# A change to a kernel

A Trainium2 kernel in raw Bass. Each change is traced through the code before it is run; then its result is given, and at the end why.

## The inputs

From the reference program:

~~~python
D_MODEL = 1024
BATCH = 1
SEQ = 512
DEPTH = 2
CTX_LEN = 256
GRID_W = 64
N_EVEN = (DEPTH + 1) // 2
N_ODD = DEPTH // 2
EPS = 1e-6
D_FOURIER = D_MODEL // 2
N_FOURIER_GROUPS = 4
FOURIER_GROUP_DIM = D_FOURIER // N_FOURIER_GROUPS
D_HYENA = D_MODEL // 2
HYENA_EMB_DIM = 33
HYENA_BANDS = (HYENA_EMB_DIM - 1) // 2
HYENA_FILTER_WIDTH = 64
HYENA_TARGET = 1e-2
HYENA_FAST_DECAY_PCT = 0.3
HYENA_SLOW_DECAY_PCT = 1.5
HYENA_MIN_DECAY = math.log(HYENA_TARGET) / HYENA_FAST_DECAY_PCT
HYENA_MAX_DECAY = math.log(HYENA_TARGET) / HYENA_SLOW_DECAY_PCT
MLA_HEADS = 16
Q_LORA_RANK = 256
KV_LORA_RANK = 128
QK_NOPE_DIM = 64
QK_ROPE_DIM = 32
V_HEAD_DIM = 64
QK_HEAD_DIM = QK_NOPE_DIM + QK_ROPE_DIM
ROPE_THETA = 10000.0
Q_BLOCK = 128
D_FF = 2816
N_MEM = 256
DA_HEADS = 4
DA_HEAD_DIM = 64
DA_V_DIM = 2 * DA_HEAD_DIM
DA_WIDTH = DA_HEADS * DA_V_DIM
HG_HEADS = 4
HG_DK = 128
HG_DV = 128
HG_WIDTH = HG_HEADS * HG_DV
HG_CHUNK = 64
HG_MIN_FORGET = 1e-20
MX_HEADS = 4
CONV_W = 3
def setup_inputs(seed=0):
    out = dict(first_inputs(seed))
    for name, value in second_inputs(seed + 1).items():
        if name != "x":
            out[name + "_2"] = value
    return out
def setup_inputs(seed=0):
    import zlib
    import numpy as np
    out = dict(_drawn_inputs(seed))
    spreads = {}
    factors = {'ctx': 3.252,
     'norm1': 7.996,
     'norm2': 33.733,
     'b_mod': 3.244,
     'ffn_conv_b': 64.0,
     'hy_conv_b': 8.0,
     'hy_filt_b1': 8.0,
     'hy_filt_b2': 8.0,
     'hy_filt_b3': 8.0,
     'hy_freq': 8.0,
     'mla_q_a_norm': 63.108,
     'mla_kv_a_norm': 64.0,
     'mla_q_norm': 58.258,
     'mla_k_norm': 64.0,
     'da_lambda_2': 3.129,
     'da_norm_g_2': 33.149,
     'hg_lb_fwd_2': 8.0,
     'hg_lb_bwd_2': 8.0,
     'hg_norm_g_2': 29.293,
     'conv_b_2': 6.651,
     'mem_2': 4.727,
     'w_mem_kv_2': 4.661}
    for name, (base, spread) in spreads.items():
        noise = np.random.default_rng([zlib.crc32(name.encode()), seed]).standard_normal(out[name].shape)
        drawn = base * np.exp(spread * noise) if base else spread * noise
        out[name] = __import__('jax').numpy.asarray(drawn.astype(out[name].dtype))
    for name, factor in factors.items():
        out[name] = (out[name] * factor).astype(out[name].dtype)
    return out
~~~

## The kernel

This version passes the check below. Parts that the changes do not touch are left out, as marked.

~~~python
import math
from contextlib import ExitStack
from functools import partial
from itertools import chain, count
import numpy as np
import concourse.bass as bass
from concourse import mybir
ALU = mybir.AluOpType
ACT = mybir.ActivationFunctionType
AX = mybir.AxisListType.X
F32 = mybir.dt.float32
F32R = mybir.dt.float32r
I32 = mybir.dt.int32
U8 = mybir.dt.uint8
D = 1024
S = 512
SC = 256
DFF = 2816
FT = DFF // 128
EPS = 1e-6
LN_EPS = 1e-5
GUESS = 1597463007.0
ALPHA = 4.0 ** 0.25
SLOTS = 9
SPLITS = 3
SLOT = 1024
NT = 8
ARENA = 27200
PCOLS = {}
_at = 0
for _n, _w in [("c", 8), ("c_ctx", 8), ("norm1", 16), ("norm2", 16), ("b_mod", 96), ("ffn_conv_w", 132),
               ("ffn_conv_b", 44), ("hy_conv_w", 36), ("hy_conv_b", 12), ("hy_bias", 4),
               ("mla_q_a_norm", 2), ("mla_kv_a_norm", 1), ("ln_in_g_2", 8), ("ln_in_b_2", 8),
               ("hg_lb_fwd_2", 8), ("hg_lb_bwd_2", 8), ("ln1_g_2", 16), ("ln1_b_2", 16),
               ("conv_w_2", 264), ("conv_b_2", 88), ("ln2_g_2", 16), ("ln2_b_2", 16),
               ("filt", 4)]:
    PCOLS[_n] = _at
    _at += _w
NP = _at
ROWS = {"mla_q_norm": 0, "mla_k_norm": 96, "da_norm_g_2": 192, "hg_norm_g_2": 448, "da_lambda_2": 704}
NROW = 1216
class Steps:
    counted = False
    def __init__(self, sem):
        self.sem, self.n, self.value = sem, 0, {}
    def up(self, *key):
        self.n += 1
        if key:
            assert Steps.counted or key not in self.value, key
            self.value[key] = self.n
        return self.sem, 1
    def at(self, *key):
        if not Steps.counted:
            return self.sem, self.value.get(key, 0)
        return self.sem, self.value[key]
    def now(self):
        return self.sem, self.n
    def mark(self, *key):
        self.value[key] = self.n
class Work:
    def __init__(self, sem, name):
        self.pe, self.v = Steps(sem(f"{name}_matmuls")), Steps(sem(f"{name}_vector"))
        self.a, self.g = Steps(sem(f"{name}_scalar")), Steps(sem(f"{name}_gpsimd"))
    def every(self):
        return [self.pe, self.v, self.a, self.g]
    def start(self):
        for s in self.every():
            s.n = 0
class Banks:
    def __init__(self):
# ... lines 71 to 81 stand in the diff
        self.former[key], self.holder[b], self.place[key] = self.holder[b], key, b
        return b
    def release(self, pool):
        for b in self.pools.pop(pool):
            self.kept.discard(b)
            self.turn.remove(b)
            self.turn.append(b)
    def take(self, *key):
        b = next(x for x in self.turn if x not in self.kept)
        self.turn.remove(b)
        self.turn.append(b)
        self.former[key], self.holder[b] = self.holder[b], key
        self.place[key] = b
        return b
    def hold(self, *key):
        b = next((x for x in self.kept if self.holder[x][0] == key[0]), None)
        if b is None:
            b = self.take(*key)
            self.kept.add(b)
            return b
        self.former[key], self.holder[b], self.place[key] = self.holder[b], key, b
        return b
    def emptied(self, key, steps, *name):
        up = steps.up(*name)
        self.empty[key] = (steps.sem, steps.n)
        return up
    def free(self, *key):
        before = self.former[key]
        if before is None:
            return None, 0
        return self.empty[before] if Steps.counted else (None, 0)
class Nothing:
    def __getattr__(self, name):
        return self
    def __call__(self, *args, **kw):
        return self
class Engine:
    def __init__(self, e):
        self.e, self.met = e, {}
    def wait_ge(self, sem, value):
        if value > self.met.get(id(sem), 0):
            self.met[id(sem)] = value
            self.e.wait_ge(sem, value)
class TensorE(Engine):
    def __init__(self, e):
        super().__init__(e)
        self.transpose = e.transpose
        self.matmul = partial(e.matmul, skip_group_check=True)
class VectorE(Engine):
    def __init__(self, e):
        super().__init__(e)
        self.tensor_tensor, self.tensor_scalar, self.tensor_copy = e.tensor_tensor, e.tensor_scalar, e.tensor_copy
        self.scalar_tensor_tensor, self.tensor_reduce = e.scalar_tensor_tensor, e.tensor_reduce
        self.reciprocal, self.memset, self.copy_predicated = e.reciprocal, e.memset, e.copy_predicated
        self.tensor_tensor_scan = e.tensor_tensor_scan
class ScalarE(Engine):
    def __init__(self, e):
        super().__init__(e)
        self.copy, self.activation, self.mul = e.copy, e.activation, e.mul
class GpSimdE(Engine):
    def __init__(self, e):
        super().__init__(e)
        self.tensor_tensor, self.tensor_copy, self.memset = e.tensor_tensor, e.tensor_copy, e.memset
class Ring:
    def __init__(self, tile, sems):
        self.tile, self.sems, self.splits = tile, sems, []
        self.order, self.place, self.freed, self.beside = [], {}, {}, {}
        self.start()
    def start(self):
        self.n, self.p, self.asked, self.cast, self.rest = 0, 0, 0, 0, 0
    def raw(self, src, n, parts=128):
        if self.n == len(self.order):
            self.order.append((src, parts, n))
        self.n += 1
        return self.n - 1
    def ask(self, upto):
        while self.asked < min(upto, len(self.splits)):
            src, n = self.splits[self.asked]
            self.place[self.asked] = self.raw(src, n)
            self.asked += 1
    def next(self):
        self.p += 1
        self.ask(self.p + SPLITS)
        return self.p - 1
    def here(self, name):
        at = self.beside.setdefault(self.n, [])
        if name not in at:
            at.append(name)
    def ap(self, r):
        src, parts, n = self.order[r]
        return self.tile[0:parts, r % SLOTS, 0:n]
    def landed(self, r):
        return self.sems[r % SLOTS], 16 * (r // SLOTS + 1)
    def frees(self, r, steps, *name):
        up = steps.up(*name)
        self.freed[r] = (steps.sem, steps.n)
        return up
    def frees_too(self, r, steps):
        self.freed[r] = (steps.sem, steps.n)
class Parts:
    def __init__(self, high, low):
        self.high, self.low = high, low
    def __call__(self, k):
        return [self.low(k)]
class Group:
    def __init__(self, key, units):
        self.key, self.units = key, units
        self.last, self.kt = units[-1][0], units[-1][2]
class Linear:
    def __init__(self, ring, name):
        self.ring, self.name, self.groups = ring, name, []
    def group(self, key, srcs):
        units = []
        for src, n, k0, k1 in srcs:
            units.append((len(self.ring.splits), k0, k1))
            self.ring.splits.append((src, n))
        self.groups.append(Group(key, units))
        return self
    def rows(self, src, n0, n1, kt, per=8, k0=0, kind="n"):
        for n in range(n0, n1):
            self.group((kind, n) if kind != "n" else n,
                       [(src[n][:, (k0 + a) * 128:(k0 + min(a + per, kt)) * 128], (min(a + per, kt) - a) * 128,
                         a, min(a + per, kt)) for a in range(0, kt, per)])
        return self
    def crossed(self, src, n, kt, per):
        units = [[] for _ in range(n)]
        for a in range(0, kt, per):
            for x in range(n):
                units[x].append((len(self.ring.splits), a, a + per))
                self.ring.splits.append((src[x][:, a * 128:(a + per) * 128], per * 128))
        self.groups += [Group(x, u) for x, u in enumerate(units)]
        return self
def last_of(gen):
    for _ in gen:
        pass
def program(nc, dr, out):
    ctx = ExitStack()
    with ctx:
        def sb(name, shape, dt=F32):
            return ctx.enter_context(nc.sbuf_tensor(name, shape, dt))
        def sem(name):
            return ctx.enter_context(nc.semaphore(name))
        X = sb("X", [128, 8, S])
        CX = sb("CX", [128, 8, SC])
        ringt = sb("ring", [128, SLOTS, SLOT])
        pv = sb("pv", [128, NP])
        rows = sb("rows", [128, NROW])
        mods = [sb("mod0", [128, 48, 2]), sb("mod1", [128, 48, 2])]
        cs = sb("cs", [128, 8, 32])
        pick = sb("pick", [128, 32])
        spare = sb("spare", [128, 1])
        sm = sb("sm", [128, 448])
        ident = sb("ident", [128, 128])
        ones = sb("ones", [128, 128])
        masks = sb("masks", [128, 5 * 128], U8)
        T = sb("T", [128, NT, 512])
        WH = sb("WH", [128, SPLITS, SLOT], F32R)
        WL = sb("WL", [128, SPLITS, SLOT], F32R)
        base = (nc.sbuf_base + 31) // 32 * 32
        slab = sb("slab", [128, ARENA + 8])
        AR = nc.alloc_sbuf_tensor_at("AR", [128, ARENA], F32, offset=base)
        FR = nc.alloc_sbuf_tensor_at("FR", [128, 12, 2, 512], F32R, offset=base)
# ... lines 244 to 249 stand in the diff
        for w_ in ("split", "mod", "norm", "lin", "filt", "four", "hyena", "ffn", "mla", "att", "turn", "da", "mem",
                   "hgrn", "start"):
            works[w_] = Work(sem, w_)
        split, mod, nm, lin, filt, four = (works[x] for x in ("split", "mod", "norm", "lin", "filt", "four"))
        hy, fw, mla, att, trn, da, mem, hg, st0 = (works[x] for x in ("hyena", "ffn", "mla", "att", "turn", "da", "mem",
                                                                     "hgrn", "start"))
        lds = {}
        for x in ("pv", "ident", "x", "cx", "rows", "masks", "pos", "invf", "z", "fw", "rope", "cond in", "cond late", "mem0", "mem1"):
            lds[x] = (sem(f"{x}_landed"), 16)
        def ps(*key):
            return PS[bank.place[key]]
        def col(name, i, parts=128):
            return pv[0:parts, PCOLS[name] + i:PCOLS[name] + i + 1]
        def buf(off, *dims):
            n = 1
            for d in dims:
                n *= d
            assert off + n <= ARENA, (off, n)
            a = AR[:, off:off + n]
            if len(dims) == 2:
                a = a.rearrange("p (a b) -> p a b", a=dims[0])
            elif len(dims) == 3:
                a = a.rearrange("p (a b c) -> p a b c", a=dims[0], b=dims[1])
            return a
        def hx(k):
            return HX[:, k, 0, :], HX[:, k, 1, :]
        def hc(k):
            return HC[:, k, 0, :], HC[:, k, 1, :]
        halves = (hx, hc)
        xs = (X, CX)
        def chunk(name, lead, c):
            return [(dr[name][lead][c][q], 1024, 2 * q, 2 * q + 2) for q in range(4)]
        def ffn_plan(name, wname, dname, i, nst):
            sizes = [6, 6, 5, 5] if nst == 2 else [11, 11]
            L = Linear(ring, name)
            L.sizes, L.bounds, L.nst, L.i = sizes, [sum(sizes[:p]) for p in range(len(sizes) + 1)], nst, i
            L.down_last = []
            up, down = dr[wname][i], dr[dname][i]
            for p in range(len(sizes)):
                L.rows(up, 2 * (L.bounds[p] + (p > 0)), 2 * L.bounds[p + 1], 8, kind="up")
                if p + 1 < len(sizes):
                    L.rows(up, 2 * L.bounds[p + 1], 2 * L.bounds[p + 1] + 2, 8, kind="up")
                L.rows(down, 0, 8, sizes[p], per=6, k0=L.bounds[p], kind=p)
                L.down_last.append(L.groups[-1].last)
            return L
        L_in = Linear(ring, "fh_in").rows(dr["fh_w_in"], 0, 2, 8)
        L_in.rows(dr["fh_w_in"], 4, 16, 8).rows(dr["fh_w_in"], 2, 4, 8)
        L_out = Linear(ring, "fh_out").rows(dr["fh_w_out"], 0, 8, 8)
        L_ffn0 = ffn_plan("ffn0", "ffn_w_up", "ffn_w_down", 0, 2)
        L_a = Linear(ring, "mla_a").rows(dr["mla_w_a"], 0, 3, 8)
        L_o = Linear(ring, "mla_o").rows(dr["mla_w_o"], 0, 8, 8)
        L_ffn1 = ffn_plan("ffn1", "ffn_w_up", "ffn_w_down", 1, 1)
        L_tok, L_mq, L_hg, L_hv, L_mix, L_ffb = [], [], [], [], [], []
        for l_ in range(2):
            t_ = Linear(ring, f"tok{l_}")
            for c_ in range(3):
                t_.group(c_, chunk("w_in_tok", l_, c_))
            L_tok.append(t_)
            L_mq.append(Linear(ring, f"mq{l_}").rows(dr["w_in_feat"][l_], 12, 16, 8))
            L_hg.append(Linear(ring, f"hg{l_}").rows(dr["w_in_feat"][l_], 0, 12, 8))
            t_ = Linear(ring, f"hv{l_}")
            for c_ in (3, 4):
                t_.group(c_, chunk("w_in_tok", l_, c_))
            L_hv.append(t_)
            L_mix.append(Linear(ring, f"mix{l_}").crossed(dr["w_out"][l_], 2, 12, 6).rows(dr["w_out"][l_], 2, 8, 12, per=6))
            L_ffb.append(ffn_plan(f"ffb{l_}", "w_up", "w_down", l_, 1))
        in_vector = {p + 2 for t_ in L_hv for g_ in t_.groups for p, _, _ in g_.units}
        def low_done(p):
            return (split.v if p in in_vector else split.g).at("low", p)
        def rest_v(dve, p):
            n, r = ring.splits[p][1], ring.place.get(p, 0)
            dve.wait_ge(*split.a.at("high", p))
            dve.tensor_tensor(WL[:, p % SPLITS, 0:n], ring.ap(r), WH[:, p % SPLITS, 0:n],
                              ALU.subtract).then_inc(*ring.frees(r, split.v, "low", p))
        def cast_to(act, upto):
            while ring.cast <= min(upto, len(ring.splits) - 1):
                p = ring.cast
                ring.cast += 1
                n = ring.splits[p][1]
                r = ring.place.get(p, 0)
# ... lines 330 to 346 left out
        def pair_pieces_pe(pe, L, ins, pair):
            opened = []
            for g in pair:
# ... lines 350 to 352 left out
                opened.append((g, streams, [bank.take(L.name, g.key, i) for i in range(len(streams))], p))
# ... lines 354 to 425 left out
        def token_tiles_pe(pe, L, g, ready):
            bs = [bank.take(L.name, g.key, t) for t in range(4)]
            bank.kept.update(bs)
            for p, k0, k1 in g.units:
                assert ring.next() == p
                pe.wait_ge(*low_done(p))
                for k in range(k0, k1):
# ... lines 433 to 446 left out
                    if k == 7:
                        bank.kept.difference_update(bs)
# ... lines 449 to 454 left out
        def row_pieces_pe(pe, c):
            b = bank.take_in("mod", "mod", c) if "mod" in bank.pools else bank.take("mod", c)
# ... lines 457 to 468 left out
        def turned_pe(pe, c, b, at):
# ... lines 470 to 473 left out
            m.then_inc(*mod.pe.up("turned", c))
        def row_a(act, c):
            act.wait_ge(*mod.pe.at("row", c, 3))
            i = PLACE[c]
            if i >= 2:
                act.wait_ge(*mod.pe.at("turned", next(x for x in PLACE if PLACE[x] == i - 2)))
            act.copy(row_of(c), ps("mod", c)[:, :]).then_inc(*bank.emptied(("mod", c), mod.a, "row", c))
        def added_v(dve, key, c, n):
            i, f = c // 12, c % 12
            at = PCOLS["b_mod"] + 48 * i + 4 * f
            dve.wait_ge(*mod.pe.at("turned", c + n - 1))
# ... lines 485 to 489 left out
        def adaln_pe(pe, chunks, apart=False):
            def turned(c):
                b = bank.take_in("mod_t", "mod_t", c) if "mod_t" in bank.pools else bank.take("mod_t", c)
# ... lines 493 to 497 left out
            for c in chunks:
# ... lines 499 to 502 left out
                if before is not None:
                    turned(before)
                before = c
                yield
            turned(before)
# ... lines 508 to 527 left out
        def columns_pe(part, skip, per):
            for _ in range(skip):
                yield
            units = COLUMNS[part]
# ... lines 532 to 546 left out
        def columns_v(dve, part, name, junk, skip, per):
# ... lines 548 to 550 left out
            units = COLUMNS[part]
# ... lines 552 to 587 left out
        def scales_v(dve, i, name, part):
            dve.wait_ge(*mod.v.now())
            for s in range(2):
                d = sm[:, 80 + 8 * s:88 + 8 * s]
                dve.scalar_tensor_tensor(d, mods[i][:, part * 8:part * 8 + 8, s], 1.0,
# ... lines 593 to 633 left out
                pool.tensor_copy(T[:, acc, 0:N], src).then_inc(*nm.g.up("add", name, k))
            else:
                pool.wait_ge(*nm.g.at("add", name, k - 1))
                pool.tensor_tensor(T[:, acc, 0:N], T[:, acc, 0:N], src, ALU.add).then_inc(*nm.g.up("add", name, k))
# ... lines 638 to 642 left out
        def whole_pe(pe, name, N, at, shared=None):
# ... lines 644 to 664 left out
        def mod_streams(name, i, part, gains):
            res = []
            for s in range(2):
                res.append(Stream(name + "xc"[s], lambda k, s=s: xs[s][:, k, :], (S, SC)[s],
                                  lambda k, s=s: sm[:, 80 + 8 * s + k:81 + 8 * s + k],
                                  lambda k, s=s: mods[i][:, part * 8 + k, s:s + 1], halves[s],
# ... lines 671 to 718 left out
        def kept_a(act, name, sts, casts):
            for j, (k, s) in enumerate(part_items(sts)):
# ... lines 721 to 724 left out
                act.activation(d, d, ACT.Identity, bias=q.bias(k)).then_inc(*nm.a.up("kept", name, k))
# ... lines 726 to 805 left out
        def residual_v(dve, L, g, n, part, layer, nst):
            for s in range(nst):
                d = xs[s][:, n, :]
                dve.wait_ge(*split.pe.at("used", g.last))
                dve.scalar_tensor_tensor(d, ps(L.name, g.key, s)[:, 0:(S, SC)[s]],
                                         mods[layer][:, part * 8 + n, s:s + 1], d, ALU.mult, ALU.add).then_inc(
# ... lines 812 to 1233 left out
        def mixer_pe(pe, side):
# ... lines 1235 to 1240 left out
            bank.claim("mod", 1)
            bank.claim("mod_t", 1)
# ... lines 1243 to 1259 left out
            bank.release("mod")
            bank.release("mod_t")
# ... lines 1262 to 1658 left out
        def turned_heads_pe(pe, n, h, x, what):
            src, ts, dst = turns(h)[x]
            b = bank.take("turn", n, h, x)
            pe.wait_ge(*bank.free("turn", n, h, x))
# ... lines 1663 to 1665 left out
            m.then_inc(*mla.pe.up("turn", n, h, x))
        def heads_evict(eng, copy, W, n, h, odd):
            for x, (src, ts, dst) in enumerate(turns(h)):
                if (3 * h + x) % 2 == odd and (n or x):
                    eng.wait_ge(*mla.pe.at("turn", n, h, x))
                    copy(dst(n % 2), ps("turn", n, h, x)[0:96, 0:len(ts) * 128]).then_inc(
                        *bank.emptied(("turn", n, h, x), W))
        def heads_a(act, n):
            for t in range(4):
                act.wait_ge(*mla.pe.at("q", n, t))
                if n:
                    act.wait_ge(*mla.pe.at("turn", n - 1, 3, 2))
# ... lines 1678 to 1683 left out
            if n >= 2:
                act.wait_ge(*att.pe.at("values", 4 * n - 5))
# ... lines 1686 to 1696 left out
            if n == 0:
                for h in range(4):
                    act.wait_ge(*mla.pe.at("turn", 0, h, 0))
                    act.copy(turns(h)[0][2](0), ps("turn", 0, h, 0)[0:96, :]).then_inc(
                        *bank.emptied(("turn", 0, h, 0), mla.a))
# ... lines 1702 to 1764 left out
            yield
            mean_v(dve, n, 3)
            yield
            mean_v(dve, n, 4)
            key_factors_v(dve, n)
            yield
            key_v(dve, n, 2)
            key_v(dve, n, 3)
            yield
            key_v(dve, n, 4)
            mla.v.mark("heads", n)
            yield
            for h in range(4):
                heads_evict(dve, dve.tensor_copy, mla.v, n, h, 0)
                mla.v.mark("made", n, h)
                yield
        def item(i):
            n, j = divmod(i, 16)
            return n, j // 8 * 2 + j // 2 % 2, j // 4 % 2 * 2 + j % 2
        def sums(i):
            return st[:, (i % 4) * 8:(i % 4) * 8 + 8]
        def factor(of, i):
            n, h, t = item(i)
            return of[:, n % 2, 4 * t + h:4 * t + h + 1]
        CUTS = ((0, 512), (512, 768))
        def lat_scores_pe(pe, i, j):
            n, h, t = item(i)
            c0, c1 = CUTS[j]
            pe.wait_ge(*mla.v.at("made", n, h))
            pe.wait_ge(*mla.a.at("made", n, h))
            b = bank.take_in(f"scores{j}", "ls", i, j)
            pe.wait_ge(*bank.free("ls", i, j))
            pe.matmul(PS[b][:, 0:c1 - c0], QT[n % 2][0:96, h, t * 128:t * 128 + 128], KT[n % 2][0:96, h, c0:c1], True,
                      True).then_inc(*att.pe.up("scores", i, j))
        def lat_max_v(dve, i):
            s8 = sums(i)
            if i >= 4:
                dve.wait_ge(*att.g.at("scaled", i - 4))
                dve.wait_ge(*att.a.at("exp", i - 4, 0))
            for j, (c0, c1) in enumerate(CUTS):
                dve.wait_ge(*att.pe.at("scores", i, j))
                dve.tensor_reduce(s8[:, j:j + 1], ps("ls", i, j)[:, 0:c1 - c0], AX, ALU.max).then_inc(*att.v.up())
            dve.wait_ge(*att.v.now())
            dve.scalar_tensor_tensor(s8[:, 2:3], s8[:, 0:1], s8[:, 1:2], factor(nrq, i), ALU.max, ALU.mult).then_inc(
                *att.v.up("max", i))
        def lat_exp_a(act, i):
            s8 = sums(i)
            act.wait_ge(*att.v.at("max", i))
            if i >= 3:
                act.wait_ge(*att.pe.at("turn", i - 3, 1))
            for j, (c0, c1) in reversed(tuple(enumerate(CUTS))):
                act.activation(Pb[i % 3][:, c0:c1], ps("ls", i, j)[:, 0:c1 - c0], ACT.Exp, bias=s8[:, 2:3],
                               scale=factor(rq, i), accum_out=s8[:, 3 + j:4 + j]).then_inc(
                    *bank.emptied(("ls", i, j), att.a, "exp", i, j))
        def lat_sum_v(dve, i):
            s8 = sums(i)
            dve.wait_ge(*att.a.at("exp", i, 0))
            dve.tensor_tensor(s8[:, 5:6], s8[:, 3:4], s8[:, 4:5], ALU.add).then_inc(*att.v.up())
            dve.wait_ge(*att.v.now())
            dve.reciprocal(s8[:, 5:6], s8[:, 5:6]).then_inc(*att.v.up("sum", i))
        def lat_scale_g(pool, i):
            pool.wait_ge(*att.v.at("sum", i))
            pool.wait_ge(*att.a.at("exp", i, 0))
            pool.tensor_tensor(Pb[i % 3], Pb[i % 3], sums(i)[:, 5:6].to_broadcast([128, 768]), ALU.mult).then_inc(
                *att.g.up("scaled", i))
        def lat_turn_pe(pe, i):
            for x in range(2):
                b = bank.take("lt", i, x)
                pe.wait_ge(*bank.free("lt", i, x))
                pe.wait_ge(*att.g.at("scaled", i))
                for o, j in enumerate(range(4 * x, 4 + 2 * x)):
                    m = pe.transpose(PS[b][:, o * 128:o * 128 + 128], Pb[i % 3][:, j * 128:j * 128 + 128], ident[:, :])
                m.then_inc(*att.pe.up("turn", i, x))
        def lat_turn_a(act, i):
            n, h, t = item(i)
            if i >= 8:
                act.wait_ge(*att.pe.at("values", i // 4 - 2))
            for x in range(2):
                act.wait_ge(*att.pe.at("turn", i, x))
                k = 4 - 2 * x
# ... lines 1845 to 1868 stand in the diff
            if q < 6:
                act.copy(OT[:, q, :], ps("lv", q)[:, :]).then_inc(*bank.emptied(("lv", q), att.a, "values", q))
            else:
                act.copy(mixed(q)[0], ps("lv", q)[:, :]).then_inc(*trn.a.up("o", q))
        def lat_high_a(act, k):
            act.wait_ge(*att.a.at("values", k))
            act.wait_ge(*mla.pe.at("turn", 3, 3, 2))
            act.wait_ge(*att.pe.at("values", 11))
            act.copy(mixed(k)[0], OT[:, k, :]).then_inc(*trn.a.up("o", k))
        def lat_low_v(dve, k):
            dve.wait_ge(*trn.a.at("o", k))
            if k < 6:
                dve.tensor_tensor(mixed(k)[1], OT[:, k, :], mixed(k)[0], ALU.subtract).then_inc(*trn.v.up("o", k))
            else:
                dve.tensor_tensor(mixed(k)[1], ps("lv", k)[:, :], mixed(k)[0], ALU.subtract).then_inc(
                    *bank.emptied(("lv", k), trn.v, "o", k))
        def latent(heads, last_mod, front, turn, back, values, high, banks=lambda: None):
            for x, _ in enumerate(heads(0)):
                if x in (7, 9, 10):
                    next(last_mod, None)
# ... lines 1889 to 1895 stand in the diff
                if i < 64:
                    front(i)
                if 0 <= i - 3 < 64:
# ... lines 1899 to 1906 stand in the diff
                    high(i - 55)
        def latent_mods_pe(pe):
            rows_pe(pe, 19)
            rows_pe(pe, 20)
            yield
            b = bank.take("mod_n", 19)
            pe.wait_ge(*bank.free("mod_n", 19))
            turned_pe(pe, 19, b, 0)
            last = row_pieces_pe(pe, 21)
            next(last)
            next(last)
            yield
            last_of(last)
            turned_pe(pe, 20, b, 8)
            turned_pe(pe, 21, b, 16)
            yield
        def latent_mods_v(dve):
            yield
            yield
            some_v(dve, 19, 3)
            yield
        def latent_mods_a(act):
            row_a(act, 19)
            row_a(act, 20)
            yield
            yield
            row_a(act, 21)
            yield
# ... lines 1935 to 1941 stand in the diff
            out = pair_pieces_pe(pe, L_o, lambda g: [(mixed, S, Parts(lambda k: trn.a.at("o", k), lambda k: trn.v.at("o", k)))], L_o.groups[:2])
# ... lines 1943 to 1954 stand in the diff
            last_of(out)
        def latent_v(dve):
            def back(i):
                if i < 64:
                    lat_max_v(dve, i)
# ... lines 1960 to 1966 stand in the diff
                    lat_low_v(dve, k - 1)
            latent(lambda n: heads_v(dve, n), latent_mods_v(dve), Nothing(), Nothing(), back, values, high)
        def latent_a(act):
            def back(i):
                if i < 64:
                    lat_exp_a(act, i)
            def high(k):
                if k < 6:
                    lat_high_a(act, k)
            latent(lambda n: heads_a(act, n), latent_mods_a(act), Nothing(), lambda i: lat_turn_a(act, i), back,
                   lambda v, part: lat_values_a(act, v, part), high)
        def latent_g(pool):
            none_ = Nothing()
            def back(i):
                if i:
                    lat_scale_g(pool, i - 1)
            latent(lambda n: heads_g(pool, n), iter(()), none_, none_, back, none_, none_)
        def mla_out_pe(pe):
            linear_pe(pe, L_o, lambda g: [(mixed, S, Parts(lambda k: trn.a.at("o", k), lambda k: trn.v.at("o", k)))], groups=L_o.groups[2:])
            norm_pe(pe, ["n3x"], 22)
        def mla_out_a(act):
            for g in L_o.groups:
                cast_to(act, g.last + 2)
                residual_a(act, L_o, g, g.key, ["n3x"])
            cast_to(act, g.last + 3)
        def mla_out_v(dve):
            for g in L_o.groups:
                residual_v(dve, L_o, g, g.key, 2, 1, 1)
        def mla_out_g(pool):
            for g in L_o.groups:
                rest_to(pool, g.last + 2)
                residual_g(pool, g.key, ["n3x"])
            rest_to(pool, g.last + 3)
        class Attention:
            def __init__(self, name, q, keys, vals, scale, o, wdt, P, PT, ready):
                self.name, self.q, self.keys, self.vals, self.scale, self.o = name, q, keys, vals, scale, o
                self.wdt, self.P, self.PT, self.ready = wdt, P, PT, ready
                self.nk = sum(x.shape[1] for x in keys(0)) // 128
            def stats(self, i):
                return st[:, (i % 4) * 8:(i % 4) * 8 + 8]
        def scores_pe(pe, A, i):
            for j, kap in enumerate(A.keys(i)):
                b = bank.take("s", A.name, i, j)
                pe.wait_ge(*bank.free("s", A.name, i, j))
                pe.wait_ge(*A.ready(i))
                pe.matmul(PS[b][:, 0:kap.shape[1]], A.q(i), kap, True, True).then_inc(*att.pe.up("scores", A.name, i, j))
        def exp_v(dve, A, i):
            s8, n = A.stats(i), len(A.keys(i))
            for j, kap in enumerate(A.keys(i)):
                dve.wait_ge(*att.pe.at("scores", A.name, i, j))
                dve.tensor_reduce(s8[:, j:j + 1], ps("s", A.name, i, j)[:, 0:kap.shape[1]], AX, ALU.max).then_inc(
                    *att.v.up())
            dve.wait_ge(*att.v.now())
            if n == 2:
                dve.tensor_scalar(s8[:, 2:3], s8[:, 0:1], s8[:, 1:2], -A.scale, ALU.max, ALU.mult).then_inc(
                    *att.v.up("max", A.name, i))
            else:
                dve.tensor_scalar(s8[:, 2:3], s8[:, 0:1], -A.scale, None, ALU.mult).then_inc(
                    *att.v.up("max", A.name, i))
        def exp_a(act, A, i):
            s8, o = A.stats(i), 0
            act.wait_ge(*att.v.at("max", A.name, i))
            if i >= 2:
                act.wait_ge(*att.pe.at("turn", A.name, i - 2, 0 if A.nk <= 4 else 1))
            for j, kap in enumerate(A.keys(i)):
                n = kap.shape[1]
                act.activation(A.P[:, i % 2, o:o + n], ps("s", A.name, i, j)[:, 0:n], ACT.Exp, bias=s8[:, 2:3],
                               scale=A.scale, accum_out=s8[:, 3 + j:4 + j]).then_inc(
                    *bank.emptied(("s", A.name, i, j), att.a, "exp", A.name, i, j))
                o += n
        def turn_pe(pe, A, i):
            for x in range(0, A.nk, 4):
                b = bank.take("t", A.name, i, x // 4)
                pe.wait_ge(*bank.free("t", A.name, i, x // 4))
                pe.wait_ge(*att.a.at("exp", A.name, i, len(A.keys(i)) - 1))
                for j in range(x, min(A.nk, x + 4)):
                    m = pe.transpose(PS[b][:, (j - x) * 128:(j - x + 1) * 128], A.P[:, i % 2, j * 128:j * 128 + 128],
                                     ident[:, :])
                m.then_inc(*att.pe.up("turn", A.name, i, x // 4))
        def turn_a(act, A, i):
            act.wait_ge(*att.pe.at("turn", A.name, i, 0))
            if i >= 2:
                act.wait_ge(*att.pe.at("values", A.name, i - 2))
            n = min(A.nk, 4) * 128
            act.copy(A.PT[:, i % 2, 0:n], ps("t", A.name, i, 0)[:, 0:n]).then_inc(
                *bank.emptied(("t", A.name, i, 0), att.a, "turn", A.name, i))
        def turn_v(dve, A, i):
            if A.nk > 4:
                dve.wait_ge(*att.pe.at("turn", A.name, i, 1))
                if i >= 2:
                    dve.wait_ge(*att.pe.at("values", A.name, i - 2))
                dve.tensor_copy(A.PT[:, i % 2, 512:A.nk * 128], ps("t", A.name, i, 1)[:, 0:A.nk * 128 - 512]).then_inc(
                    *bank.emptied(("t", A.name, i, 1), att.v, "turn", A.name, i))
        def values_pe(pe, A, i):
            b = bank.take("v", A.name, i)
            pe.wait_ge(*bank.free("v", A.name, i))
            pe.wait_ge(*att.a.at("turn", A.name, i))
            if A.nk > 4:
                pe.wait_ge(*att.v.at("turn", A.name, i))
# ... lines 2066 to 2068 left out
            m.then_inc(*att.pe.up("values", A.name, i))
        def values_v(dve, A, i):
# ... lines 2071 to 2077 left out
            dve.wait_ge(*att.pe.at("values", A.name, i))
            dve.tensor_scalar(A.o(i), ps("v", A.name, i)[:, 0:A.wdt], s8[:, 5:6], None, ALU.mult).then_inc(
                *bank.emptied(("v", A.name, i), att.v, "out", A.name, i))
        def plus_v(dve, L, g, n, first, kept):
# ... lines 2082 to 2084 left out
            if first:
                dve.wait_ge(*nm.a.at("kept", kept, n))
# ... lines 2087 to 2110 left out
        def tok_pe(pe, l, ready):
            for g in L_tok[l].groups:
                token_pe(pe, L_tok[l], g, ready)
            for h in range(4):
                for x, (src, dst) in enumerate(((qt, qT2), (kt_, kT2))):
# ... lines 2116 to 2120 left out
                    m.then_inc(*da.pe.up("turn", l, h, x))
        def tok_a(act, l):
# ... lines 2123 to 2128 left out
            for h in range(4):
                act.wait_ge(*da.pe.at("turn", l, h, 1))
                act.copy(kT2[:, h, :], ps("qk", l, h, 1)[:, :]).then_inc(
                    *bank.emptied(("qk", l, h, 1), da.a, "turned", l, h))
# ... lines 2133 to 2135 left out
        def tok_v(dve, l):
# ... lines 2137 to 2145 left out
            for h in range(4):
                dve.wait_ge(*da.pe.at("turn", l, h, 0))
                dve.tensor_copy(qT2[:, h, :], ps("qk", l, h, 0)[:, :]).then_inc(
                    *bank.emptied(("qk", l, h, 0), da.v, "turned", l, h))
# ... lines 2150 to 2165 left out
        def da_pe(pe, l, stage, i):
            h, c = i // 4, (i % 4) * 128
            if stage == 0:
                for d in range(2):
                    b = bank.take_in("ds", "ds", l, i, d)
                    pe.wait_ge(*bank.free("ds", l, i, d))
                    pe.wait_ge(*da.a.at("turned", l, 3))
                    pe.wait_ge(*da.v.at("turned", l, 3))
# ... lines 2174 to 2182 left out
            elif stage == 4:
# ... lines 2184 to 2189 left out
                m.then_inc(*da.pe.up("values", l, i))
# ... lines 2191 to 2208 left out
        def da_a(act, l, stage, i):
            s8 = st[:, (i % 4) * 8:(i % 4) * 8 + 8]
            if stage == 1:
                act.wait_ge(*da.v.at("max", l, i))
                act.wait_ge(*da.a.at("turned", l, 3))
                act.wait_ge(*da.v.at("turned", l, 3))
# ... lines 2215 to 2220 left out
            elif stage == 3:
                act.wait_ge(*da.pe.at("flip", l, i))
                if i >= 2:
                    act.wait_ge(*da.pe.at("values", l, i - 2))
                act.copy(PT2[:, i % 2, :], ps("dt", l, i)[:, :]).then_inc(
                    *bank.emptied(("dt", l, i), da.a, "flip", l, i))
            elif stage == 4:
                h = i // 4
                act.wait_ge(*da.pe.at("values", l, i))
# ... lines 2230 to 2294 left out
        def filled(l):
            turns, n, ends = [0] * 21, 0, list(range(8, 41, 8))[:5 - l]
            for t, k in enumerate(PIECES[l]):
                n += k
                while ends and n >= ends[0]:
                    turns[t + 1] += 1
                    ends.pop(0)
# ... lines 2302 to 2634 left out
        def recurrence(tiles, equal, level, far, out, finish, mix):
# ... lines 2636 to 2643 left out
            for h in range(6):
# ... lines 2645 to 2648 left out
                if 1 <= h < 5:
                    out(h - 1)
                    ends.append(finish(h - 1))
# ... lines 2652 to 2730 left out
        def mix_v(dve, l, kept):
            for k in range(8, 12):
                mix_low_v(dve, l, k)
            for g in L_mix[l].groups:
                plus_v(dve, L_mix[l], g, g.key, True, kept)
# ... lines 2736 to 2742 left out
        def ffb_v(dve, l, kept):
            def down(dve, L, g):
                plus_v(dve, L, g, g.key[1], g.key[0] == 0, kept)
# ... lines 2746 to 2753 left out
        def tensor(pe):
# ... lines 2755 to 2781 left out
            for l in range(2):
                ready = parts_done(ins_of[l].name, [ins_of[l]], 0, True)
                tok_pe(pe, l, ready)
                bank.claim("ds", 4)
                bank.claim("mq", 2)
                diff(lambda stage, i: da_pe(pe, l, stage, i), mem_pe(pe, l, ready), (4, 3, 0), PIECES[l])
                bank.release("ds")
                bank.release("mq")
                A = mem_attention(l)
                bank.claim("first", 3)
                memory(lambda stage, i: (scores_pe, Nothing(), turn_pe, values_pe)[stage](pe, A, i),
                       recur_first_pe(pe, l, ready))
                bank.release("first")
# ... lines 2795 to 2948 left out
        def sync(sp):
# ... lines 2950 to 2954 left out
            for r in range(len(ring.order) + 1):
                for name in ring.beside.get(r, ()):
# ... lines 2957 to 2971 left out
                    elif name == "mem0":
                        sp.wait_ge(*att.pe.at("values", 15))
# ... lines 2974 to 2995 left out
        for w_ in works.values():
# ... lines 2997 to 3015 left out
def constants():
# ... lines 3017 to 3027 left out
    for L in (S, SC):
# ... lines 3029 to 3032 left out
        zs.append(np.concatenate([tt[:, None], np.cos(a), -np.sin(a)], 1).T)
# ... lines 3034 to 3036 left out
        dec += list(d.reshape(L // 256, 2, 128, 512).transpose(0, 2, 1, 3).reshape(L // 256, 128, 1024))
# ... lines 3038 to 3061 left out
def kernel(**inputs):
# ... lines 3063 to 3082 left out
    for n in PCOLS:
        if n == "filt":
            z = _np.zeros((64,), _np.float32)
            cols = [a["hy_freq"][0], a["hy_filt_b1"][0], a["hy_filt_b2"][0], a["hy_filt_b3"][0]]
            pvs.append(_np.stack([_np.concatenate([v, z]) for v in cols], 1))
        else:
            pvs.append(feat(a[n].reshape(-1)))
# ... lines 3090 to 3138 left out
~~~

## The check

Each version is built for the chip and then run in the instruction-level simulator with its race detector on. The run must end, and the outputs must be finite and agree with the reference within bounds. A version can fail by a data race, a semaphore race, a deadlock, NaN or inf, wrong values, a read of memory that it has not written, or a refusal by the build. The simulator fills memory that was never written with NaN and refuses most reads of bytes that still belong to an earlier tile.

## Change 1, to the kernel above

~~~diff
--- before.py
+++ after.py
@@ -71,11 +71,23 @@
         self.empty = {}
         self.start()
     def start(self):
-        self.turn, self.holder, self.kept = list(range(8)), [None] * 8, set()
+        self.turn, self.holder, self.kept = list(range(8)), [None] * 24, set()
         self.place, self.former, self.pools = {}, {}, {}
     def claim(self, pool, n):
         self.pools[pool] = [x for x in self.turn if x not in self.kept][:n]
         self.kept.update(self.pools[pool])
+    def claim_halves(self, pool):
+        b = next(x for x in self.turn if x not in self.kept)
+        self.kept.add(b)
+        self.pools[pool] = [8 + 2 * b, 9 + 2 * b]
+        self.holder[8 + 2 * b] = self.holder[9 + 2 * b] = self.holder[b]
+    def release_halves(self, pool):
+        last = self.pools.pop(pool)[-1]
+        b = last // 2 - 4
+        self.holder[b] = self.holder[last]
+        self.kept.discard(b)
+        self.turn.remove(b)
+        self.turn.append(b)
     def take_in(self, pool, *key):
         b = self.pools[pool].pop(0)
         self.pools[pool].append(b)
@@ -244,6 +256,7 @@
         HX = nc.alloc_sbuf_tensor_at("HX", [128, 8, 2, S], F32R, offset=base + 4 * 12288)
         HC = nc.alloc_sbuf_tensor_at("HC", [128, 8, 2, SC], F32R, offset=base + 4 * 20480)
         PS = [ctx.enter_context(nc.psum_tensor(f"ps{i}", [128, 512], F32)) for i in range(8)]
+        PS += [PS[i // 2][:, i % 2 * 256:i % 2 * 256 + 256] for i in range(16)]
         bank = Banks()
         ring = Ring(ringt, [sem(f"ring{i}_landed") for i in range(SLOTS)])
         works = {}
@@ -1845,24 +1858,22 @@
                 act.copy(PT[h % 2][:, 4 * x:4 * x + k, t * 128:t * 128 + 128],
                          ps("lt", i, x)[:, 0:128 * k].rearrange("p (a b) -> p a b", a=k)).then_inc(
                     *bank.emptied(("lt", i, x), att.a, "turned", i, x))
-        def lat_values_pe(pe, v, part):
+        def lat_values_pe(pe, v):
             n, q = v // 4, v // 2
             c0 = v % 2 * 256
-            if part == 0 and v % 2 == 0:
+            if v % 2 == 0:
                 bank.hold("lv", q)
                 pe.wait_ge(*bank.free("lv", q))
-            if part == 0:
-                pe.wait_ge(*att.a.at("turned", 4 * v + 3, 1))
+            pe.wait_ge(*att.a.at("turned", 4 * v + 3, 1))
             o = ps("lv", q)
-            for j in range(2 * part, 2 * part + 2):
+            for j in range(6):
                 for x in range(2):
                     c = (q % 2 * 2 + x) * 64
                     m = pe.matmul(o[64 * x:64 * x + 64, c0:c0 + 256], VT[n % 2][:, j, c:c + 64], PT[x][:, j, c0:c0 + 256],
                                   j == 0, j == 5)
-            if part == 2:
-                m.then_inc(*att.pe.up("values", v))
+            m.then_inc(*att.pe.up("values", v))
         def lat_values_a(act, v, part):
-            if part < 3 or v % 2 == 0:
+            if part != 1 or v % 2 == 0:
                 return
             q = v // 2
             act.wait_ge(*att.pe.at("values", v))
@@ -1889,7 +1900,7 @@
             last_of(last_mod)
             banks()
             beside = iter(())
-            for i in range(71):
+            for i in range(72):
                 if i < 64 and i % 16 == 0:
                     last_of(beside)
                     beside = heads(i // 16 + 1) if i < 48 else iter(())
@@ -1899,8 +1910,8 @@
                     turn(i - 3)
                 if i < 65:
                     back(i)
-                if i >= 7:
-                    values(*divmod(i - 7, 4))
+                if i >= 8:
+                    values(*divmod(i - 8, 4))
                 if i % 16 >= 1:
                     next(beside, None)
                 if 55 <= i < 62:
@@ -1935,7 +1946,7 @@
         def latent_pe(pe):
             def banks():
                 bank.claim("scores0", 2)
-                bank.claim("scores1", 1)
+                bank.claim_halves("scores1")
             def back(i):
                 if i < 64:
                     lat_scores_pe(pe, i, 1)
@@ -1943,12 +1954,12 @@
             def values(v, part):
                 if (v, part) == (14, 0):
                     bank.release("scores0")
-                    bank.release("scores1")
+                    bank.release_halves("scores1")
                 if v >= 14 and part == 0:
                     next(out)
                     bank.kept.update(bank.place[L_o.name, g.key, 0] for g in L_o.groups[:2])
-                if v < 16 and part < 3:
-                    lat_values_pe(pe, v, part)
+                if v < 16 and part == 0:
+                    lat_values_pe(pe, v)
             latent(lambda n: heads_pe(pe, n), latent_mods_pe(pe), lambda i: lat_scores_pe(pe, i, 0),
                    lambda i: lat_turn_pe(pe, i), back, values, Nothing(), banks)
             bank.kept.clear()
@@ -1960,7 +1971,7 @@
                 if i:
                     lat_sum_v(dve, i - 1)
             def values(v, part):
-                if part == 3 and v in (13, 15):
+                if part == 1 and v in (13, 15):
                     lat_low_v(dve, v // 2)
             def high(k):
                 if k:
~~~

### Trace

1. Hunks in order.
- `Banks.start`: `holder` grows from 8 to 24 entries.
- New `claim_halves`/`release_halves`: one bank b is kept, and the pool becomes indices `8 + 2 * b`, `9 + 2 * b`, each with its own holder.
- `PS` gains 16 entries; entry 8+i is `PS[i // 2][:, i % 2 * 256:i % 2 * 256 + 256]`.
- `lat_values_pe` issues all 12 matmuls (j 0..5, x 0..1) in one call, with one increment `("values", v)`.
- `lat_values_a` acts at part 1 instead of part 3.
- `latent`: 72 trips; `values` starts at i = 8 with `divmod(i - 8, 4)`.
- `latent_pe`: `scores1` is claimed and released as halves; the values matmuls go out at part 0.
- `latent_v`: `lat_low_v` for v in (13, 15) moves from part 3 to part 1.

2. Index arithmetic. For b = 3 the pool is [14, 15]; `PS[14]` is list item 6, `PS[3][:, 0:256]`, and `PS[15]` is `PS[3][:, 256:512]`. In `release_halves`, 14 // 2 - 4 = 3 and 15 // 2 - 4 = 3. The top index is 9 + 14 = 23, inside 24 entries. `CUTS[1]` is (512, 768), so the scores matmul writes `PS[b][:, 0:256]`: 96 contraction rows, 128 partitions, 256 fp32 columns, exactly one half of 1 KiB. The operand is legal for TensorE. `hold` reads `holder[x]` only for x in `kept`, which holds whole-bank numbers; for the kept bank b it still reads the key held before the claim, as `claim` left it.

3. What `bank.free("ls", i, 1)` returns. Before the change the pool had one bank, so `former[("ls", i, 1)]` was `("ls", i-1, 1)`, whose emptying is the increment `("exp", i-1, 1)` on `att.a`. After the change `take_in` alternates:
- i = 0 takes half A, former is the bank's earlier holder.
- i = 1 takes half B, former is the same earlier holder.
- i = 2 takes A, former `("ls", 0, 1)`.
- i = 37 takes B, former `("ls", 35, 1)`.
- i = 63 takes B, former `("ls", 61, 1)`.
The wait on `("exp", i-1, 1)` is gone and is replaced by `("exp", i-2, 1)`.

4. Does another wait on TensorE still put the matmul of item i behind the readers of item i-1? Per trip i TensorE runs `front(i)`, `turn(i - 3)`, `back(i)`, then `values`.
- `front(i)` waits on `("made", n, h)` and on `bank.free("ls", i, 0)`. With two banks in `scores0` this is `("exp", i-2, 0)`.
- `lat_turn_pe(pe, i-3)` waits on `("scaled", i-3)`, which follows `("exp", i-3, 0)`, and on the bank for `("lt", i-3, x)`, emptied by an earlier copy such as `("turned", i-4, x)`. On ScalarE trip i-1 issues `turn(i - 4)` before `back(i-1)`, so that copy precedes the exp of item i-1.
- `lat_values_pe` in trip i-1 waits on `("turned", 4v+3, 1)`. With i-1 = 8+4v this is item i-6, issued by ScalarE in trip i-3.
With `("turned", i-4, x)` as that copy, none of these reaches `("max", i-1)` or `("exp", i-1, 1)`.

5. The first trips by hand. Trip 0: TensorE writes half A and increments `("scores", 0, 1)`. VectorE waits on that value and issues `tensor_reduce(s8[:, 1:2], ps("ls", 0, 1)[:, 0:256], ...)`, reading half A on all 128 partitions. ScalarE waits on `("max", 0)` and, through `reversed`, reads half A first. Trip 1: TensorE issues `front(1)` (item 1 is n 0, h 0, t 1, so the `made` waits are already met; the second `scores0` bank is free), `turn` is skipped because i - 3 < 0, `back(1)` waits only on the bank's earlier holder, already met in trip 0. The matmul into half B therefore follows two matmuls after `("scores", 0, 1)` with no wait on either reader of half A.

6. Is that a conflict although the bytes differ? The Trainium skill, page "PSUM — Partial Sum Buffer", states that two engines on one bank and quadrant at once raise a collision whether or not the columns are the same, that readers then get wrong data, and that PSUM must be guarded by bank and quadrant, not by address. Both halves lie in one 2 KiB bank and both accesses span all four quadrants. The TensorE write of half B and the VectorE and ScalarE reads of half A are unordered. The same pair recurs at every i from 1 to 63 where no other bank wait covers it: the write of item i against the reads of item i-1. In the other direction, VectorE's reduce of item i on one half waits on `("scores", i, 1)` only, which no longer implies `("exp", i-1, 1)`, so it can also meet ScalarE's read of the other half. This is a PSUM bank conflict.

7. `first_mm` across halves. Each scores matmul carries `True, True`. It clears the written bits of the whole bank but not the data; no group accumulates there, so the other half's values survive. No numeric fault arises from this alone.

8. Release. `(14, 0)` now falls at i = 64, after `back(63)`. The last taken half is at the end of the pool, so `holder[b]` becomes `("ls", 63, 1)`. The next user waits on `("exp", 63, 1)`, issued on ScalarE after `("exp", 62, 1)` on the same counter, so the value covers both halves.

9. Merged values matmuls. For v = 0 at i = 8 TensorE waits on `("turned", 3, 1)`, issued by ScalarE at trip 6. The flags `j == 0`, `j == 5` are unchanged; x = 0 and x = 1 write partitions 0..63 and 64..127, different quadrants. `item` gives v = 0 items 0..3 with t in {0, 1}, columns 0:256, and v = 1 t in {2, 3}, columns 256:512. `lat_turn_a` for item 8 overwrites columns 0:128 at trip 11 behind `("values", 0)`, issued at trip 8. For item 63 it waits on `("values", 13)`, issued at trip 60. No cycle forms.

10. The `lv` bank. `hold` reuses it; v = 2 at trip 16 waits on the emptying of `("lv", 0)`, which ScalarE issues at v = 1, part 1, trip 13, behind `("values", 1)` from trip 12. Trip 71 gives (15, 3), so every v up to 15 meets parts 0 and 1, and `next(out)` runs twice, at trips 64 and 68.

11. Low parts. VectorE issues `lat_low_v(dve, 6)` at trip 61, waiting on `("o", 6)`, which ScalarE issues in trip 61. ScalarE increments `trn.a` for k = 0..5 at trips 55..60, for k = 6 at 61 and k = 7 at 69, in rising order. `lat_high_a(act, 5)` at trip 60 waits on `("values", 5)`, issued at trip 53. On VectorE `("o", 6)` is counted before `("o", 5)` within trip 61; waits look values up by key, so each gets its own count. `heads_a` waits on `("values", 4n-5)`: n = 2 needs v = 3, now issued at trip 20, one trip earlier than its old last part at 21. The inner steps of the heads generators are left out.

12. Weighing. The reschedule of the values work closes on printed waits. The fault is the pair in steps 5 and 6: the matmul in `lat_scores_pe` for `("ls", i, 1)` writes one half of a bank while the reads of the other half are unordered with it, from trip 1 on, with TensorE free to run straight into the readers' window. The forecast is a data race in the form of a PSUM bank conflict.

Verdict before the run: it fails with a data race (chance of passing: 17 in 100).

### Result

The version failed with a data race.

~~~text
PsumBankConflict: PSUM bank conflict (core 0): DVE READ(ps0) and the earlier PE WRITE(ps0) both use PSUM bank 0, partitions 0-31, and nothing orders them: the earlier instruction is PE instruction #4954 and engine DVE is only synchronized with PE instructions through #4952.
Prior Instruction I-6813 :  PE Matmult out=[dt.float32@ps0_set+256:[[512, 128], [1, 256]]] in=[dt.float32@AR_49_set+9920:[[27200, 96], [1, 256]], dt.float32@AR_49_set+7488:[[27200, 96], [1, 128]]] start_tensor_calc=True stop_tensor_calc=True tile_size=(128, 128) tile_position=(0, 0)  update:S[att_matmuls]++1
Current Instruction I-19295 : DVE TensorReduce wait:S[att_matmuls]>=2 out=[dt.float32@sm_set+225:[[448, 128], [1, 1]]] in=[dt.float32@ps0_set:[[512, 128], [1, 256]]] op=AluOpType.max axis=AxisListType.X  update:S[att_vector]++1
~~~

## Trying a fix

Steps 5 and 6 found this: PE #4954 is item 1's matmul into `ps0+256`; the DVE reduce of item 0 reads `ps0` after `att_matmuls>=2`, PE #4952. A repair can order readers of one half before writes to the other; `("exp", i - 1, 1)` follows both.

~~~diff
--- before.py
+++ after.py
@@ -1808,4 +1808,6 @@
             b = bank.take_in(f"scores{j}", "ls", i, j)
             pe.wait_ge(*bank.free("ls", i, j))
+            if j == 1 and i:
+                pe.wait_ge(*att.a.at("exp", i - 1, 1))
             pe.matmul(PS[b][:, 0:c1 - c0], QT[n % 2][0:96, h, t * 128:t * 128 + 128], KT[n % 2][0:96, h, c0:c1], True,
                       True).then_inc(*att.pe.up("scores", i, j))
~~~

ScalarE's exp waits for `("max", i - 1)`, so its count covers the VectorE reduce too, and the reduce of item i then follows ScalarE's read. The kernel before the change had this same wait through its single bank, and ScalarE needs nothing from TensorE's `back(i)` to reach it, so no cycle should form. The halves and merged values matmuls stay. What remains is a second fault hidden in the values schedule or in left-out lines. Chance of passing: 87 in 100.

The patched version passed the check.

The run confirms that ordering item i's matmul behind `("exp", i - 1, 1)` clears the conflict, with the rescheduled values work in place; it was not run on a chip. The patch cures the fault. It gives up what the halves could add: a write to one half no longer overlaps the reads of the other, as with one bank. No other printed pool uses halves. The forecast's "no cycle should form" leaned partly on left-out heads lines.

## Why change 1 failed

The rule comes from the Trainium skill, page "PSUM — Partial Sum Buffer", and from the message: two engines must not use one bank and quadrant unordered, even at disjoint columns.

Before the change, the single holder of the `scores1` bank protected these lines, through `bank.free`. A chip could meet this fault, since nothing keeps the accesses apart: by that page an overlap in time raises `PSUM_COLLISION` and readers mostly get wrong data.

The trace in hindsight. The forecast was right. Steps 3, 5 and 6 decided it, and step 5 named the reported pair.

Step 6 is false in "waits on `("scores", i, 1)` only": `lat_max_v` also waits on `("scores", i, 0)` and, for i >= 4, on `("scaled", i - 4)` and `("exp", i - 4, 0)`. None reaches item i-1's last read, so the conclusion stands.

Step 4's former holder of the `lt` bank rests on left-out lines, which take banks from the same turn list, and step 6's "every i from 1 to 63" rests on left-out heads lines (not run). The patched version keeps the rescheduled values work, which supports steps 9 to 11 in the simulator. It also keeps the half views and `release_halves`, which supports steps 2, 7 and 8 there.

To carry over. When a change splits one PSUM bank by columns into alternating buffers, check that every write and read of either half is still ordered against other engines' accesses to the other half on the same quadrants; tracking holders per half drops the bank-level wait.
